# A change to a kernel

A Trainium2 kernel in Tile. Each change is traced through the code before it is run; then its result is given, and at the end why.

## The inputs

From the reference program:

~~~python
D_MODEL = 1024
BATCH = 1
SEQ = 512
DEPTH = 1
CTX_LEN = 256
GRID_W = 64
FOURIER_W = 512
FOURIER_GROUPS = 8
RWKV_W = D_MODEL - FOURIER_W
HEAD = 64
N_HEADS = RWKV_W // HEAD
N_DIR = 2
DECAY_RANK = 64
ICLR_RANK = 64
GATE_RANK = 128
D_FF = 2816
RWKV_PROJ_W = 3 * RWKV_W + N_DIR * DECAY_RANK + N_DIR * ICLR_RANK + GATE_RANK
PROJ_W = FOURIER_W + RWKV_PROJ_W
NORM_EPS = 1e-6
GN_EPS = 64e-5
KK_EPS = 1e-12
N_HEADS_2 = 8
HEAD_DIM = 64
D_ATT = N_HEADS_2 * HEAD_DIM
WIN_ROWS_MAX = 8
WIN_COLS = 16
D_CONV = 512
CONV_WIDTH = 31
N_GROUPS = 4
EXPERTS_PER_GROUP = 8
N_EXPERTS = N_GROUPS * EXPERTS_PER_GROUP
TOP_K_IN_GROUP = 2
D_EXPERT = 512
MOE_BLOCK = 128
NEG_INF = -1e30
Q0 = 0
K0 = Q0 + D_ATT
V0 = K0 + D_ATT
GLU0 = V0 + D_ATT
GA0 = GLU0 + 2 * D_CONV
GB0 = GA0 + D_MODEL
D_IN = GB0 + D_MODEL
_drawn_inputs = setup_inputs
def setup_inputs(seed=0):
    out = dict(first_inputs(seed))
    for name, value in second_inputs(seed + 1).items():
        if name != "x":
            out[name + "_2"] = value
    return out
def setup_inputs(seed=0):
    import zlib
    import numpy as np
    out = dict(_drawn_inputs(seed))
    spreads = {}
    factors = {'ctx': 3.136,
     'c_ctx': 5.579,
     'norm1_g': 2.714,
     'norm2_g': 3.098,
     'decay_w2': 8.0,
     'iclr_a2': 5.759,
     'k_k': 8.0,
     'k_a': 5.389,
     'gn_g': 8.0,
     'gn_b': 8.0,
     'fourier_g': 4.579,
     'ffn_conv_b': 6.745,
     'ctx_2': 3.907,
     'b_mod_2': 6.845,
     'norm_mix_2': 8.0,
     'rpb_2': 8.0,
     'conv_b_2': 8.0,
     'conv_ln_g_2': 8.0,
     'conv_ln_b_2': 8.0,
     'norm_ffn_2': 4.977,
     'b_router_group_2': 8.0,
     'b_router_expert_2': 8.0,
     'final_norm_2': 2.832}
    for name, (base, spread) in spreads.items():
        noise = np.random.default_rng([zlib.crc32(name.encode()), seed]).standard_normal(out[name].shape)
        drawn = base * np.exp(spread * noise) if base else spread * noise
        out[name] = jnp.asarray(drawn.astype(out[name].dtype))
    for name, factor in factors.items():
        out[name] = (out[name] * factor).astype(out[name].dtype)
    return out
~~~

## The kernel

This version passes the check below. Parts that the changes do not touch are left out, as marked.

~~~python
import math
from contextlib import ExitStack
import numpy as np
import concourse.bass as bass
import concourse.tile as tile
from concourse import mybir
from concourse._compat import with_exitstack
F32 = mybir.dt.float32
F32R = mybir.dt.float32r
BF16 = mybir.dt.bfloat16
I32 = mybir.dt.int32
AF = mybir.ActivationFunctionType
OP = mybir.AluOpType
# ... lines 14 to 16 left out
D = 1024
T = 512
TC = 256
# ... lines 20 to 38 left out
def _masks():
# ... lines 40 to 44 left out
    for d, name in ((0, "maska_f"), (1, "maska_b")):
        st = (i < t) if d == 0 else (i > t)
# ... lines 47 to 50 left out
    i = np.arange(128)
    same = lambda s: (i[:, None] // s) == (i[None, :] // s)
    for d, nm in ((0, "f"), (1, "b")):
        tri = (i[:, None] > i[None, :]) if d == 0 else (i[:, None] < i[None, :])
        ms = []
        for s in (16, 32):
            ms.append((same(2 * s) & ~same(s) & tri).astype(np.float32))
        c["lvl_" + nm] = np.concatenate(ms, axis=1)
    c["eye16"] = np.tile(np.eye(16, dtype=np.float32).reshape(1, 256), (128, 1))
    rp = np.ones((128, 8, 65), np.float32)
# ... lines 61 to 63 left out
def _dft():
    k = np.arange(64)
    ang = 2 * np.pi * ((k[:, None] * k[None, :]) % 64) / 64
    C, S = np.cos(ang), np.sin(ang)
    cs = np.zeros((128, 4, 128))
    for g in range(2):
        gs = slice(64 * g, 64 * g + 64)
        for i, a in enumerate((-S, C, S, -C)):
            cs[gs, i, gs] = a
    ang = 2 * np.pi * ((np.arange(128)[:, None] * np.arange(T)[None, :]) % T) / T
# ... lines 74 to 77 left out
    return cs.reshape(128, 512).astype(np.float32), np.ascontiguousarray(
        np.stack([lay(hi), lay(lo)], axis=1)).reshape(128, 2 * 2 * T)
def _att_mask():
    m = np.empty((8, 16, 3, 32), np.float32)
    for var, J in enumerate((0, 1, 3)):
        for c in range(16):
            ck = (0, 8, 24, 32)[J] + np.arange(32)
# ... lines 85 to 87 left out
def _router_constants():
    row = lambda a: np.tile(np.asarray(a, np.float32)[None, :], (128, 1))
    i = np.arange(128)
    return {
        "back": row(64 - np.arange(8)),
        "iota": row(np.arange(256)),
        "steps": row([64 * (j + 1) if j < 7 else 1e9 for j in range(8)]),
        "main": row(64 * np.arange(32)),
# ... lines 96 to 104 stand in the diff
        off[k] = (n, v.shape[1])
        parts.append(v)
        n += v.shape[1]
    return off, np.ascontiguousarray(np.concatenate(parts, axis=1))
def _cols(v):
    v = np.asarray(v).reshape(-1)
    return v.reshape(-1, 128).T
def _vectors(inp):
    taps = lambda w: np.concatenate([_cols(r) for r in np.asarray(w).reshape(-1, np.asarray(w).shape[-1])], axis=1)
# ... lines 114 to 132 left out
_RC_OFF, _RC = _cat(_router_constants())
@with_exitstack
def tile_kernel(ctx, tc, I, out, dump=None, stop=99):
    nc = tc.nc
    pe, dve, act, pool, sp = nc.tensor, nc.vector, nc.scalar, nc.gpsimd, nc.sync
    dump = dump or (lambda n, a: None)
    cst = ctx.enter_context(tc.tile_pool(name="cst", bufs=1))
    ps = ctx.enter_context(tc.tile_pool(name="ps", bufs=1, space=PSUM))
    opened = {}
    def opn(name, side=None):
        p = tc.tile_pool(name=name, bufs=1, side=side, reuse_waits="tile")
        opened[name] = p
        return p.__enter__()
    def cls(*names):
        for n in names or list(opened)[::-1]:
            opened.pop(n).__exit__(None, None, None)
    def bank(tag, bufs, shape=(128, 512)):
        return ps.tile(list(shape), F32, tag=tag, bufs=bufs, name=tag)
# ... lines 151 to 161 left out
    ident = C("ident")
# ... lines 163 to 171 left out
    dram = ctx.enter_context(tc.tile_pool(name="dram", bufs=1, space=bass.MemoryType.DRAM))
# ... lines 173 to 176 left out
        for tb in range(ntok // 128):
# ... lines 178 to 187 left out
    def rstd_bcast(pool_, xk, nk, ntok, dim, eps_col, tag=("nrm", 1), sqb=2):
        p4 = bank(*tag)
        for k in range(nk):
            sq = pool_.tile([128, T], F32, tag="sq", bufs=sqb, name="sq")
            act.activation(like(sq[:, :ntok], xk(k)), xk(k), AF.Square)
            j = k % 4
            pe.matmul(p4[32 * j:32 * j + 32, :ntok], ones32, sq[:, :ntok], start=k < 4, stop=k >= nk - 4,
                      skip_group_check=True)
        s4 = pool_.tile([128, T], F32, tag="sq", bufs=sqb, name="sq")
        act.activation(s4[:, :ntok], p4[:, :ntok], AF.Copy)
        nb = ntok // 128
        pc = bank(*tag)
# ... lines 200 to 217 left out
    def rsqrt_of(pool_, pk, nb, scale, eps_col):
        rc = pool_.tile([128, 2, nb, 2], F32, tag=f"rc{nb}", bufs=2, name="rc")
# ... lines 220 to 231 left out
    def modulated(pool_, xk, ntok, scale, shift, hH, hL, tag=("nrm", 1)):
# ... lines 233 to 239 left out
    class Stream:
        def __init__(self, pool_, src, kt, blk, bufs=2, eng=sp):
# ... lines 242 to 244 left out
        def fetch(self, b):
            w = min(self.blk, self.src.shape[1] - b * self.blk)
            raw = self.pool.tile([128, self.kt, self.blk], F32, tag="wraw", bufs=self.bufs, name="wraw")
            self.eng.dma_start(raw[:, :, :w], self.src[:, b * self.blk:b * self.blk + w].rearrange(
                "(k p) n -> p k n", p=128))
            return raw
        def get(self, m):
            if m in self.have:
                return self.have[m]
            per = self.blk // 128
            if m // per not in self.have.setdefault("raw", {}):
                self.have["raw"] = {m // per: self.fetch(m // per)}
            raw = self.have["raw"][m // per][:, :, (m % per) * 128:(m % per) * 128 + 128]
            H = self.parts.tile([128, self.kt, 128], F32R, tag="wH", bufs=self.pbufs, name="wH")
            L = self.parts.tile([128, self.kt, 128], F32R, tag="wL", bufs=self.pbufs, name="wL")
            act.activation(H, raw, AF.Copy)
            pool.tensor_tensor(L, raw, H.bitcast(F32), op=OP.subtract)
            return H, L
    def dense(o, wHL, k0, k1, hH, hL, start=True, stop=True, off=0):
        H, L = wHL
        n = k1 - k0
        for i, k in enumerate(range(k0, k1)):
            st, en = start and i == 0, stop and i == n - 1
# ... lines 268 to 275 left out
    MOD = cst.tile([128, 2, 2, 48], F32, name="MOD")
    def mods_parts(pool_, b, r, ncol, eng=sp):
        W, bias = ((I["ada_w"], "ada_b"), (I["w_mod_2"], "b_mod_2"))[b]
# ... lines 279 to 290 left out
        pt = bank("nrm", 1)
# ... lines 292 to 299 left out
        for _ in mods_parts(*a):
# ... lines 301 to 309 left out
    def mvec(b, v, which, k):
        i = ("sh1", "sc1", "g1", "sh2", "sc2", "g2").index(which) * 8 + k
        return MOD[:, b, v, i:i + 1]
    SCL = cst.tile([128, 2, 2, 2, 8], F32, name="SCL")
# ... lines 314 to 351 left out
    ws = Stream(inr, I["w_in"], 8, 128)
    ws.pbufs = 1
    ws.have[8] = ws.get(8)
# ... lines 355 to 367 left out
        act.activation(y, x, AF.Copy, scale=cw(1))
# ... lines 369 to 372 left out
    NT = T + TC
    cls("ph0")
    ph2 = opn("ph2")
    ws.parts, ws.pbufs = ph2, 2
    KK = ph2.tile([128, 4, NT], F32, name="KK")
    KS = bank("nrm", 1)[:, :48].rearrange("p (i b h) -> p i b h", i=4, h=2)
    def joint(m):
        if m < 16:
            st = ph2.tile([128, NT], F32, tag="kv", bufs=2, name="kv")
        if 8 <= m < 12:
            sq = ph2.tile([128, NT], F32, tag="sqk", bufs=2, name="sqk")
        w = ws.get(m)
        pc = bank("ch", 2)[:, :TC]
# ... lines 386 to 403 left out
        for b0, nb in ((0, 2), (2, 4)):
            pt = bank("inv", 2)
# ... lines 406 to 414 left out
    rc = rsqrt_of(ph2, KS.rearrange("p i b h -> p (i b) h"), 24, 1.0, 1)
# ... lines 416 to 434 left out
    ws.parts, ws.pbufs = inr, 1
    def late():
        jobs = iter(range(2, 6))
        for i, m in enumerate((0, 1, 2, 3, 4, 5, 6, 7, 18)):
# ... lines 439 to 448 left out
            raw = inr.tile([128, T], F32, tag="st", bufs=2, name="st")
# ... lines 450 to 453 left out
            st = inr.tile([128, T], F32, tag="st", bufs=2, name="st")
# ... lines 455 to 463 left out
    SEG = {}
# ... lines 465 to 467 left out
        bD.append(dram.tile([16, PITCH], F32, name=f"bD{d}"))
# ... lines 469 to 487 left out
    def prep(d, s):
# ... lines 489 to 500 left out
        for src, w, col in ((TW, W2, 0), (AD, A2, 1)):
# ... lines 502 to 505 left out
            for p in range(4):
                x = pp[:, 128 * p:128 * p + 128]
                o = av[:, p, :] if col else sg[:, p, :, 1:]
                act.activation(o, x if col else x.rearrange("p (c t) -> p c t", c=2), AF.Tanh, scale=0.5,
                               bias=half[:, col, 4 * d + p:4 * d + p + 1])
# ... lines 511 to 520 left out
        act.activation(Ef, sg, AF.Exp, scale=-sgn)
        act.activation(Eb, sg, AF.Exp, scale=sgn, bias=bias_c[:, 3:4])
        yield
        PC = rq.tile([128, 4, 2, 1], F32, tag=f"PC{d}", bufs=3, name="PC")
# ... lines 525 to 527 left out
        ex, inc = (slice(0, 64), slice(1, 65)) if d == 0 else (slice(1, 65), slice(0, 64))
        ch = lambda a: a.rearrange("p a (c t) -> p a c t", c=2)
# ... lines 530 to 555 left out
    def scores(d, j):
# ... lines 557 to 563 left out
        for h in range(2):
            hs = slice(64 * h, 64 * h + 64)
            pa = bank("mm", 3).rearrange("p (q a t) -> p q a t", q=4, a=2)
# ... lines 567 to 583 left out
        for h in range(2):
            hs = slice(64 * h, 64 * h + 64)
            pt = bank("mm", 3)[:, :256].rearrange("p (q n) -> p q n", q=4)
# ... lines 587 to 591 left out
    def base(d):
# ... lines 593 to 595 left out
        W = rx.tile([64, 16, 16], F32, tag="Wt", bufs=2, name="Wt")
# ... lines 597 to 619 left out
    def levels(d, j):
# ... lines 621 to 627 left out
        for l, w in enumerate((16, 32)):
# ... lines 629 to 631 left out
            if l:
                pt = bank("inv", 2).rearrange("p (q n) -> p q n", q=4)
# ... lines 634 to 647 left out
            for p in range(4):
                for hs in heads:
                    pe.matmul(pp[hs, p, :], N[:, p, hs], half(X, 1 - d)[:, p], start=True, stop=True,
                              skip_group_check=True)
# ... lines 652 to 660 left out
    def chain(d, j):
# ... lines 662 to 679 left out
        if j < 11:
            if d == 0:
                pc = PC[:, :, c, :]
            else:
                s2, c2 = where(d, j + 1)
                pc = SEG[d, s2][2][:, :, c2, :]
# ... lines 686 to 698 left out
        if s >= 2:
            lc = (t0 - TC) // 64 + c
            py = ps2[:, 1]
            for p in range(4):
                for hs in heads:
                    pe.matmul(py[hs, p, :], GV[hs, p, hs], AR[hs, p, c, 1, :], start=True, stop=False,
                              skip_group_check=True)
                for h, hs in enumerate(heads):
                    pe.matmul(py[hs, p, :], UV[:, p, hs], Ar[:, p, h, :], start=False, stop=True,
                              skip_group_check=True)
# ... lines 709 to 762 left out
    def w_out(pool_, src0, HL, g):
        ws = Stream(pool_, I["w_out"][src0:src0 + 512, :], 4, 128, 1 if g is None else 2)
        ws.pbufs = ws.bufs
        H, L = HL
# ... lines 767 to 802 left out
    def readout(g):
# ... lines 804 to 843 left out
        rc = rsqrt_of(sub, pk, 8, 1.0 / 64, 2)
# ... lines 845 to 903 left out
    for _ in pace[0]:
        pass
    for _ in output(1):
# ... lines 907 to 918 left out
    YH = yp.tile([128, 8, T], F32R, name="YH")
    YL = yp.tile([128, 8, T], F32R, name="YL")
    with tc.tile_pool(name="ffr", bufs=1, side=RIGHT, reuse_waits="tile") as fr, tc.tile_pool(name="ffn", bufs=1, reuse_waits="tile") as fp:
# ... lines 922 to 929 left out
        def up(m):
            raw = fp.tile([128, 8, 128], F32, tag="wu", bufs=3, name="wu")
            sp.dma_start(raw, I["ffn_w_up"][:, 128 * m:128 * m + 128].rearrange("(k p) n -> p k n", p=128))
            H = fp.tile([128, 8, 128], F32R, tag="uH", bufs=2, name="uH")
            L = fp.tile([128, 8, 128], F32R, tag="uL", bufs=2, name="uL")
# ... lines 935 to 940 left out
            act.activation(y, p, AF.Identity, scale=V("ffn_conv_w", 4 * 44 + m), bias=V("ffn_conv_b", m))
            pg, yg = grid(p), grid(y)
            for dy, dx in taps:
                r0, r1, c0, c1 = max(0, -dy), 8 - max(0, dy), max(0, -dx), 64 - max(0, dx)
                o = yg[:, r0:r1, c0:c1]
                dve.scalar_tensor_tensor(o, pg[:, r0 + dy:r1 + dy, c0 + dx:c1 + dx],
                                         V("ffn_conv_w", (3 * (dy + 1) + dx + 1) * 44 + m), o, op0=OP.mult, op1=OP.add)
            return y
        def down(acc, half, i):
            raw = fp.tile([128, 512], F32, tag="wd", bufs=3, name="wd")
            sp.dma_start(raw, I["ffn_w_down"][128 * i:128 * i + 128, 512 * half:512 * half + 512])
            H = fp.tile([128, 512], F32R, tag="dH", bufs=2, name="dH")
            L = fp.tile([128, 512], F32R, tag="dL", bufs=2, name="dL")
            act.activation(H, raw, AF.Copy)
            pool.tensor_tensor(L, raw, H.bitcast(F32), op=OP.subtract)
            for j in range(4):
                cs = slice(128 * j, 128 * j + 128)
                st, en = i == 0, i == 21
                pe.matmul(acc[j], H[:, cs], AH[:, i, :], start=st, stop=False)
                pe.matmul(acc[j], H[:, cs], AL[:, i, :], start=False, stop=False)
                pe.matmul(acc[j], L[:, cs], AH[:, i, :], start=False, stop=en)
        def finish(acc, half):
            for j in range(4):
                m = 4 * half + j
                dve.scalar_tensor_tensor(xT[:, m, :], acc[j], mvec(0, 0, "g2", m), xT[:, m, :], op0=OP.mult, op1=OP.add)
        accs = lambda: [bank(t, n) for t, n in (("inv", 2), ("inv", 2), ("ch", 2), ("ch", 2))]
        acc = accs()
        for i in range(22):
            g, v = up(i), up(22 + i)
            act.activation(g, g, AF.Silu)
# ... lines 971 to 979 left out
        finish(acc, 1)
        dump("x2", xT)
        pb = rstd_bcast(fp, xk, 8, T, D, 0)
        for k in range(8):
            dve.scalar_tensor_tensor(xT[:, k, :], xT[:, k, :], V("final_g", k), pb, op0=OP.mult, op1=OP.mult)
    cls("yp")
# ... lines 986 to 991 stand in the diff
    hL = hpool.tile([128, 8, T], F32R, name="h3L")
    kh, kl = (lambda k: hH[:, k, :]), (lambda k: hL[:, k, :])
    W2 = I["w_in_2"]
    atp = tc.tile_pool(name="attp", bufs=1, reuse_waits="tile")
    ap = atp.__enter__()
    qP = ap.tile([128, 4, 4, 8, 16], F32, name="qP")
# ... lines 998 to 1001 left out
    with tc.tile_pool(name="in2", bufs=1, reuse_waits="tile") as ip:
# ... lines 1003 to 1005 left out
        load_fm(ip, I["ctx_2"], TC, cT)
        modulated(ip, lambda k: cT[:, k, :], TC, lambda k: SCL[:, 1, 1, 0, k:k + 1], lambda k: mvec(1, 1, "sh1", k),
                  lambda k: cH[:, k, :], lambda k: cL[:, k, :])
        modulated(ip, xk, T, lambda k: SCL[:, 1, 0, 0, k:k + 1], lambda k: mvec(1, 0, "sh1", k), kh, kl)
        ws = Stream(ip, W2, 8, 256)
        ck, cl = (lambda k: cH[:, k, :]), (lambda k: cL[:, k, :])
        for m in range(12):
            w = ws.get(m)
            i = m % 4
            p = bank("mm", 3)
            dense(p, w, 0, 8, kh, kl)
            if m >= 4:
                pc = bank("ch", 2)[:, :TC]
                dense(pc, w, 0, 8, ck, cl)
            if m < 4:
                for J in range(4):
                    act.activation(qP[:, i, J], p.rearrange("p (r c) -> p r c", r=8)[:, :, 16 * J:16 * J + 16], AF.Copy)
            elif m < 8:
                act.activation(kT[:, i, :], p, AF.Copy)
                dve.tensor_copy(kC[:, i, :], pc)
            else:
                vc = ip.tile([128, 4, 8, 32], F32, tag="vc", bufs=2, name="vc")
                for J, w0 in enumerate((0, 8, 24, 32)):
                    act.activation(vc[:, J], p.rearrange("p (r c) -> p r c", r=8)[:, :, w0:w0 + 32], AF.Copy)
                vx = ip.tile([128, TC], F32, tag="vx", bufs=2, name="vx")
                dve.tensor_copy(vx, pc)
                vcf = vc.rearrange("p j r c -> p (j r c)")
                for g in range(2):
                    pt = bank("inv", 2)
# ... lines 1035 to 1037 left out
                pt = bank("inv", 2)
# ... lines 1039 to 1048 left out
    with tc.tile_pool(name="att2", bufs=1, reuse_waits="tile") as tp:
        ws = Stream(tp, W2, 8, 256)
# ... lines 1051 to 1055 left out
        def conv(m):
            pa = bank("mm", 3)
            dense(pa, ws.get(12 + m), 0, 8, kh, kl)
            pg = bank("mm", 3)
# ... lines 1060 to 1075 left out
        def attend(i, J, B8):
            var = (0, 1, 1, 2)[J]
            po = bank("ch", 2)[:, :128]
            w0 = (0, 8, 24, 32)[J]
            PT = []
            for h in range(2):
                hs = slice(64 * h, 64 * h + 64)
                p = bank("mm", 3)
# ... lines 1084 to 1087 left out
                L = tp.tile([128, 256], F32, tag="Ls", bufs=2, name="Ls")
                dve.tensor_tensor(L, p[:, :256], B8[h][:, var].rearrange("p r c -> p (r c)"), op=OP.add)
                st = tp.tile([128, 8], F32, tag="st", bufs=4, name="st")
                dve.reduce_max(st[:, 0:1], L, axis=AX.X)
                dve.reduce_max(st[:, 1:2], p[:, 256:], axis=AX.X)
                dve.tensor_scalar(st[:, 2:3], st[:, 0:1], st[:, 1:2], -0.125, op0=OP.max, op1=OP.mult)
                P = tp.tile([128, T], F32, tag="P", bufs=2, name="P")
                act.activation(P[:, :256], L, AF.Exp, scale=0.125, bias=st[:, 2:3], accum_out=st[:, 3:4])
                act.activation(P[:, 256:], p[:, 256:], AF.Exp, scale=0.125, bias=st[:, 2:3], accum_out=st[:, 4:5])
                dve.tensor_tensor(st[:, 5:6], st[:, 3:4], st[:, 4:5], op=OP.add)
                dve.reciprocal(st[:, 6:7], st[:, 5:6])
                dve.tensor_scalar(P, P, st[:, 6:7], None, op0=OP.mult)
                pt = bank("inv", 2)
                for n in range(4):
                    pe.transpose(pt[:, 128 * n:128 * n + 128], P[:, 128 * n:128 * n + 128], ident)
                x = tp.tile([128, 4, 128], F32, tag="PT", bufs=2, name="PT")
                act.activation(x, pt.rearrange("p (n c) -> p n c", n=4), AF.Copy)
                PT.append(x)
            for n in range(4):
                for h in range(2):
                    hs = slice(64 * h, 64 * h + 64)
                    v = Vw[:, i, 2 * J + n, hs] if n < 2 else Vx[:, i, n - 2, hs]
                    pe.matmul(po[hs, :], v, PT[h][:, n, :], start=n == 0, stop=n == 3, skip_group_check=True)
            dve.tensor_copy(ATT[:, i, :].rearrange("p (r c) -> p r c", r=8)[:, :, 16 * J:16 * J + 16],
                            po.rearrange("p (r c) -> p r c", r=8))
        for i in range(4):
            conv(i)
            B8 = []
            for h in range(2):
                b = tp.tile([128, 3, 8, 32], F32, tag="B8", bufs=2, name="B8")
                for var, off in enumerate((16, 8, 0)):
                    pool.tensor_tensor(b[:, var], RB[:, 2 * i + h, :, off:off + 32],
                                       NM[:, var:var + 1, :].to_broadcast([128, 8, 32]), op=OP.add)
                B8.append(b)
            for J in range(4):
# ... lines 1123 to 1128 stand in the diff
        ATH = mp.tile([128, 4, T], F32R, name="ATH")
        ATL = mp.tile([128, 4, T], F32R, name="ATL")
        CH = mp.tile([128, 4, T], F32R, name="CH")
        CL = mp.tile([128, 4, T], F32R, name="CL")
        for i in range(4):
            split(ATH[:, i, :], ATL[:, i, :], ATT[:, i, :])
        mean_w = mp.tile([128, 128], F32, name="mean_w")
        pool.memset(mean_w, 1.0 / 512)
        pm = bank("nrm", 1)
        for i in range(4):
            pe.matmul(pm, mean_w, CY[:, i, :], start=i == 0, stop=i == 3)
        for i in range(4):
            dve.tensor_tensor(CY[:, i, :], CY[:, i, :], pm, op=OP.subtract)
        pb = rstd_bcast(mp, lambda k: CY[:, k, :], 4, T, 512, 0)
        for i in range(4):
            dve.tensor_tensor(CY[:, i, :], CY[:, i, :], pb, op=OP.mult)
            act.activation(CY[:, i, :], CY[:, i, :], AF.Silu, scale=V("conv_ln_g_2", i), bias=V("conv_ln_b_2", i))
            split(CH[:, i, :], CL[:, i, :], CY[:, i, :])
        dump("cy", CY)
        with tc.tile_pool(name="mrw", bufs=1, reuse_waits="tile") as mw:
            wsb = Stream(mw, W2[:, 28 * 128:], 8, 128, bufs=2)
            wsa = Stream(mw, I["w_att_out_2"], 4, 128, bufs=2)
            wsc = Stream(mw, I["w_conv_out_2"], 4, 128, bufs=2)
            for m in range(8):
                p = bank("mm", 3)
                dense(p, wsb.get(m), 0, 8, kh, kl)
                gb = mw.tile([128, T], F32, tag="gb", bufs=2, name="gb")
                act.activation(gb, p, AF.Sigmoid)
                pa = bank("inv", 2)
                dense(pa, wsa.get(m), 0, 4, lambda k: ATH[:, k, :], lambda k: ATL[:, k, :])
                pc = bank("ch", 2)
                dense(pc, wsc.get(m), 0, 4, lambda k: CH[:, k, :], lambda k: CL[:, k, :])
                dve.tensor_tensor(GA[:, m, :], GA[:, m, :], pa, op=OP.mult)
                dve.tensor_tensor(gb, gb, pc, op=OP.mult)
# ... lines 1163 to 1234 stand in the diff
            sq = mw.tile([128, T], F32, tag="sq", bufs=2, name="sq")
            act.activation(sq, x, AF.Square)
            pe.matmul(plg[:36], WR[:, m, :], x, start=m == 0, stop=m == 7)
            j = m % 4
            pe.matmul(psq[32 * j:32 * j + 32], ones32, sq, start=m < 4, stop=m >= 4, skip_group_check=True)
            pt = bank("inv", 2)
            for tb in range(4):
# ... lines 1242 to 1250 stand in the diff
        after(7)
        s4 = mw.tile([128, T], F32, tag="sq", bufs=2, name="sq")
        act.activation(s4, psq, AF.Copy)
        pc = bank("inv", 2)
        for j in range(4):
# ... lines 1256 to 1267 stand in the diff
    dump("xmid", xT)
    if stop <= 6:
        cls()
# ... lines 1271 to 1282 stand in the diff
    def bl(a, n):
        return a[:, :, None].to_broadcast([128, a.shape[1], n])
    def first_max(vals, n, nm):
        mx, eq, m2, oh = small([4], nm + "m"), small([4, n], nm + "e"), small([4], nm + "x"), small([4, n], nm + "o")
        dve.reduce_max(mx, vals, axis=AX.X)
        dve.tensor_tensor(eq, vals, bl(mx, n), op=OP.is_equal)
        dve.tensor_tensor(eq, eq, rc("back")[:, None, :n].to_broadcast([128, 4, n]), op=OP.mult)
        dve.reduce_max(m2, eq, axis=AX.X)
        dve.tensor_tensor(oh, eq, bl(m2, n), op=OP.is_equal)
        return mx, oh
    gm, goh = first_max(LG[:, :, :4], 4, "g")
# ... lines 1294 to 1299 stand in the diff
    dve.reduce_sum(es, em.rearrange("p b g e -> p b e g"), axis=AX.X)
    m1, o1 = first_max(es, 8, "t1")
    e2 = small([4, 8], "e2")
    dve.scalar_tensor_tensor(e2, o1, -1e30, es, op0=OP.mult, op1=OP.add)
    m2, o2 = first_max(e2, 8, "t2")
    exd, dn = small([4], "ex"), small([4], "dn")
    dve.tensor_tensor(exd, m2, m1, op=OP.subtract)
    act.activation(exd, exd, AF.Exp)
    OH = []
    for i, o in enumerate((o1, o2)):
        OH.append(small([4, 4, 8], f"oh{i}"))
        dve.tensor_tensor(OH[i], goh[:, :, :, None].to_broadcast([128, 4, 4, 8]),
                          o[:, :, None, :].to_broadcast([128, 4, 4, 8]), op=OP.mult)
# ... lines 1313 to 1315 left out
    pr = bank("inv", 2)
    for t2 in range(4):
        pe.matmul(pr[:, 128:160], RB16[:, 1], O[:, t2, :], start=t2 == 0, stop=t2 == 3)
    for tb in range(4):
        for t2 in range(tb + 1):
            pe.matmul(pr[:, 32 * tb:32 * tb + 32], RB16[:, 0 if t2 == tb else 1], O[:, t2, :], start=t2 == 0, stop=t2 == tb)
# ... lines 1322 to 1324 left out
    dve.tensor_tensor(big, bl(pr[:, 128:160], 8), rc("steps")[:, None, :].to_broadcast([128, 32, 8]), op=OP.is_gt)
    dve.reduce_sum(nb, big, axis=AX.X)
    dve.tensor_tensor_scan(inc, rc("ones")[:, :32], nb, initial=0.0, op0=OP.mult, op1=OP.add)
    dve.tensor_tensor(base, inc, nb, op=OP.subtract)
    dve.scalar_tensor_tensor(base, base, 64.0, rc("over"), op0=OP.mult, op1=OP.add)
    sl = small([4, 32], "sl")
    dve.scalar_tensor_tensor(sl, RK, 64.0, base[:, None, :].to_broadcast([128, 4, 32]), op0=OP.is_ge, op1=OP.mult)
    dve.tensor_tensor(sl, sl, RK, op=OP.add)
    dve.tensor_tensor(sl, sl, rc("main")[:, None, :].to_broadcast([128, 4, 32]), op=OP.add)
    for i in range(2):
        a = small([4, 32], f"sa{i}")
# ... lines 1336 to 1342 stand in the diff
        r = ex.tile([128, 2, 4], F32, tag="r", bufs=2, name="r")
        dve.tensor_scalar(r, SLF, -256.0 * b, None, op0=OP.add)
        for tb in range(4):
            t = ex.tile([128, 256], F32, tag="t", bufs=2, name="t")
# ... lines 1347 to 1408 stand in the diff
    dve.tensor_tensor(GT[:, 1, :], GT[:, 0, :], exd, op=OP.mult)
    gte, gt2 = small([4, 32], "gte"), small([4, 32], "gt2")
    dve.tensor_tensor(gte, OH[0], bl(GT[:, 0], 32), op=OP.mult)
    dve.tensor_tensor(gt2, OH[1], bl(GT[:, 1], 32), op=OP.mult)
    dve.tensor_tensor(gte, gte, gt2, op=OP.add)
    act.activation(GTE[0], gte, AF.Copy)
    dve.tensor_tensor(GTE[1], gte, GTE[0].bitcast(F32), op=OP.subtract)
    dump("gate", GT)
    ovb, ovf = small([NOV, 32], "ovb"), small([16], "ovf")
    dve.tensor_tensor(ovb, inc[:, None, :].to_broadcast([128, NOV, 32]),
                      rc("iota")[:, :NOV, None].to_broadcast([128, NOV, 32]), op=OP.is_le)
    dve.reduce_sum(ovf[:, :NOV], ovb, axis=AX.X)
    dve.tensor_scalar(ovf[:, :NOV], ovf[:, :NOV], float(NE - 1), None, op0=OP.min)
    dve.tensor_copy(ovf[:, 15:16], inc[:, 31:32])
    dve.tensor_copy(OV, ovf)
    for i in range(2):
        p = bank("inv", 2)
        for tb in range(4):
# ... lines 1427 to 1432 stand in the diff
            for tb in range(4):
# ... lines 1434 to 1451 stand in the diff
        next(h[1])
# ... lines 1453 to 1465 stand in the diff
        eb = nc.values_load(OV[0:1, bass.ds(b, 1)], engines=[ENG.SP], min_val=0, max_val=NE - 1)
        W = {}
        for n, k in (("w_exp_gate_2", 8), ("w_exp_up_2", 8), ("w_exp_down_2", 4)):
            for h in range(2):
                W[n, 0, h] = weight(I[n][bass.ds(eb, 1)].rearrange("e (p k) n -> p (e k n)", k=k)[:, 2048 * h:2048 * h + 2048])
# ... lines 1471 to 1477 stand in the diff
                dve.tensor_scalar(g[:, 64 * i:64 * i + 64], a, GT[:, i, tb:tb + 1], None, op0=OP.mult)
# ... lines 1479 to 1498 stand in the diff
        dve.scalar_tensor_tensor(xr, xr, fs[:, 2:3], FROW, op0=OP.mult, op1=OP.mult)
        sp.dma_start(out[0, 128 * tb:128 * tb + 128, :], xr)
    cls()
def _arrays(inputs):
    A = {}
    A["consts"] = _CONST
    A["masks"] = _MASK
    A["dft_c"], A["dft_t"] = _dft()
    vec = _vectors(inputs)
    A["vecs"] = np.concatenate([vec[k] for k in _VEC_N], axis=1)
    for n in ("x", "ctx", "ctx_2"):
        A[n] = np.asarray(inputs[n])[0]
    for n in ("ada_w", "w_in", "w_out", "ffn_w_up", "ffn_w_down", "w_mod_2", "w_in_2", "w_att_out_2", "w_conv_out_2",
              "w_o_2", "gate_g2", "w_exp_gate_2", "w_exp_up_2", "w_exp_down_2"):
        A[n] = np.asarray(inputs[n])[0]
    rpb = np.asarray(inputs["rpb_2"])[0]
    pad = np.zeros((8, 15, 63), rpb.dtype)
    pad[:, :, 16:47] = rpb
    rows = np.empty((8, 16, 8, 8, 48), rpb.dtype)
    for rq in range(8):
        for c in range(16):
            rows[rq, c] = pad[:, 7 - rq:15 - rq, 15 - c:63 - c]
# ... lines 1521 to 1526 stand in the diff
    A["b_router"] = np.repeat(br[None, :], 128, axis=0)
    A["fnorm_rows"] = np.repeat(np.asarray(inputs["final_norm_2"])[None, :], 128, axis=0)
    for n in ("decay_w2", "iclr_a2"):
        A[n] = np.asarray(inputs[n])[0].reshape(128, 512)
    return {k: np.ascontiguousarray(v) for k, v in A.items()}
def kernel(**inputs):
# ... lines 1533 to 1535 left out
    A = _arrays(inputs)
    I = {k: nc.dram_tensor("in_" + k, v.shape, mybir.dt.from_np(v.dtype), kind="ExternalInput").ap()
         for k, v in A.items()}
    out = nc.dram_tensor("out_0_dram", (1, T, D), F32, kind="ExternalOutput").ap()
    with tile.TileContext(nc, schedule_with_timeline_sim=True) as tc:
        tile_kernel(tc, I, out)
    r = _run(nc, [{"in_" + k: v for k, v in A.items()}], core_ids=[0])
    return r.results[0]["out_0_dram"]
~~~

## The check

Each version is built for the chip and then run in the instruction-level simulator with its race detector on. The run must end, and the outputs must be finite and agree with the reference within bounds. A version can fail by a data race, a semaphore race, a deadlock, NaN or inf, wrong values, a read of memory that it has not written, or a refusal by the build. The simulator fills memory that was never written with NaN and refuses most reads of bytes that still belong to an earlier tile. Tile gives a tile its slot at its first write; tiles of one tag take their slots in the order in which the code first writes them, while other ready work may be reordered; a deadlock over slots is found when the kernel is built.

## Change 1, to the kernel above

~~~diff
--- before.py
+++ after.py
@@ -96,9 +96,11 @@
         "over": row(64 * 31 - 64 * np.arange(32)),
         "slots": (i[:, None] + 128 * np.arange(16)[None, :]).astype(np.float32),
         "slots_over": (2048 + i[:, None] % 64).astype(np.float32),
-        "before": (i[:, None] < i[None, :]).astype(np.float32),
-        "ones": np.ones((128, 128), np.float32),
+        "ones": np.ones((128, 32), np.float32),
     }
+def _rank():
+    i = np.arange(128)
+    return np.concatenate([(i[:, None] < i[None, :]).astype(np.float32), np.ones((128, 128), np.float32)], axis=1)
 def _cat(d):
     off, parts, n = {}, [], 0
     for k, v in d.items():
@@ -986,6 +988,42 @@
     dump("x3", xT)
     if stop <= 5:
         return
+    NE, NOV, NW = 32, 15, 10
+    mc = opn("moec")
+    GROW = mc.tile([128, D], F32, name="GROW")
+    RC = mc.tile([128, _RC.shape[1]], F32, name="RC")
+    sp.dma_start(RC, I["rconst"])
+    WR = mc.tile([128, 8, 36], F32, name="WR")
+    sp.dma_start(WR, I["w_router"])
+    CB = mc.tile([128, 36], F32, name="CB")
+    sp.dma_start(CB, I["b_router"])
+    PS = mc.tile([128, 2, 8], F32, name="PS")
+    RB16 = mc.tile([128, 2, 128], BF16, name="RB16")
+    pool.dma_start(RB16.rearrange("p a n -> p (a n)"), I["rank"])
+    def rc(n):
+        o, w = _RC_OFF[n]
+        return RC[:, o:o + w]
+    def router_constants():
+        for hf in range(2):
+            pt = bank("inv", 2)
+            for k in range(4):
+                pe.transpose(pt[:, 128 * k:128 * k + 128], mvec(1, 0, "g2", 4 * hf + k).to_broadcast([128, 128]), ident)
+            act.activation(GROW[:, 512 * hf:512 * hf + 512], pt, AF.Copy)
+        md = dram.tile([2, 8, 128], F32, name="md")
+        sh = MOD[:, 1, 0, 24:32]
+        for v, a in enumerate((SCL[:, 1, 0, 1, :], sh)):
+            pt = bank("inv", 2)
+            pe.transpose(pt[:8, :128], a, ident)
+            st = mc.tile([8, 128], F32, tag="st8", bufs=1, name="st8")
+            act.activation(st, pt[:8, :128], AF.Copy)
+            sp.dma_start(md[v], st)
+            sp.dma_start(PS[:, v], md[v].rearrange("j q -> (j q)").rearrange("(p k) -> p k", k=8))
+        pc = bank("inv", 2)
+        for k in range(8):
+            pe.matmul(pc[:, :36], sh[:, k:k + 1].to_broadcast([128, 128]), WR[:, k, :], start=k == 0, stop=k == 7)
+        dve.tensor_tensor(CB, CB, pc[:, :36], op=OP.add)
+        for k in range(8):
+            dve.tensor_scalar(WR[:, k, :], WR[:, k, :], SCL[:, 1, 0, 1, k:k + 1], None, op0=OP.mult)
     hp_ = tc.tile_pool(name="h2p", bufs=1, reuse_waits="tile")
     hpool = hp_.__enter__()
     hH = hpool.tile([128, 8, T], F32R, name="h3H")
@@ -1123,6 +1161,8 @@
                 attend(i, J, B8)
                 if J % 2:
                     gate_a(2 * i + J // 2)
+            if i == 2:
+                router_constants()
     atp.__exit__(None, None, None)
     dump("att", ATT)
     with tc.tile_pool(name="mrg", bufs=1, reuse_waits="tile") as mp:
@@ -1163,72 +1203,41 @@
                 dve.tensor_tensor(GA[:, m, :], gb, GA[:, m, :], op=OP.add)
     hp_.__exit__(None, None, None)
     g3p.__exit__(None, None, None)
-    NE, NOV, NW = 32, 15, 9
     mo = opn("moe")
     XM = mo.tile([128, 4, D], F32, name="XM")
-    GROW = mo.tile([128, D], F32, name="GROW")
-    RC = mo.tile([128, _RC.shape[1]], F32, name="RC")
-    sp.dma_start(RC, I["rconst"])
-    WR = mo.tile([128, 8, 36], F32, name="WR")
-    sp.dma_start(WR, I["w_router"])
-    CB = mo.tile([128, 36], F32, name="CB")
-    sp.dma_start(CB, I["b_router"])
-    PS = mo.tile([128, 2, 8], F32, name="PS")
-    RB16 = mo.tile([128, 2, 128], BF16, name="RB16")
     RS = mo.tile([128, 2, 4], F32, name="RS")
     SLF = mo.tile([128, 2, 4], F32, name="SLF")
     GT = mo.tile([128, 2, 4], F32, name="GT")
     GTE = [mo.tile([128, 4, 32], F32R, name=f"GTE{i}") for i in range(2)]
     OV = mo.tile([128, 16], I32, name="OV")
+    LG = mo.tile([128, 4, 36], F32, name="LG")
     mwp = opn("moew")
     WLOAD = {}
     def fetch(P):
-        get = lambda n, e, k, h: weight(I[n][e].rearrange("(p k) n -> p (k n)", k=k)[:, 2048 * h:2048 * h + 2048])
         W = WLOAD[P] = {}
+        def get(n, e, k, h):
+            W[n, e % 2, h] = weight(I[n][e].rearrange("(p k) n -> p (k n)", k=k)[:, 2048 * h:2048 * h + 2048])
         for e in (2 * P, 2 * P + 1):
             for h in range(2):
                 for n in ("w_exp_gate_2", "w_exp_up_2"):
-                    W[n, e % 2, h] = get(n, e, 8, h)
+                    get(n, e, 8, h)
+                    yield
         for h in range(2):
             for e in (2 * P, 2 * P + 1):
-                W["w_exp_down_2", e % 2, h] = get("w_exp_down_2", e, 4, h)
+                get("w_exp_down_2", e, 4, h)
+                yield
     def weight(src):
         w = mwp.tile([128, 2048], F32, tag="we", bufs=NW, name="we")
         sp.dma_start(w, src)
         return w
-    def rc(n):
-        o, w = _RC_OFF[n]
-        return RC[:, o:o + w]
     with tc.tile_pool(name="wow", bufs=1, side=RIGHT, reuse_waits="tile") as mw:
-        for hf in range(2):
-            pt = bank("inv", 2)
-            for k in range(4):
-                pe.transpose(pt[:, 128 * k:128 * k + 128], mvec(1, 0, "g2", 4 * hf + k).to_broadcast([128, 128]), ident)
-            act.activation(GROW[:, 512 * hf:512 * hf + 512], pt, AF.Copy)
-        md = dram.tile([2, 8, 128], F32, name="md")
-        sh = MOD[:, 1, 0, 24:32]
-        for v, a in enumerate((SCL[:, 1, 0, 1, :], sh)):
-            pt = bank("inv", 2)
-            pe.transpose(pt[:8, :128], a, ident)
-            st = mw.tile([8, 128], F32, tag="st8", bufs=2, name="st8")
-            act.activation(st, pt[:8, :128], AF.Copy)
-            sp.dma_start(md[v], st)
-            sp.dma_start(PS[:, v], md[v].rearrange("j q -> (j q)").rearrange("(p k) -> p k", k=8))
-        pc = bank("inv", 2)
-        for k in range(8):
-            pe.matmul(pc[:, :36], sh[:, k:k + 1].to_broadcast([128, 128]), WR[:, k, :], start=k == 0, stop=k == 7)
-        dve.tensor_tensor(CB, CB, pc[:, :36], op=OP.add)
-        for k in range(8):
-            dve.tensor_scalar(WR[:, k, :], WR[:, k, :], SCL[:, 1, 0, 1, k:k + 1], None, op0=OP.mult)
-        pool.tensor_copy(RB16[:, 0], rc("before"))
-        pool.tensor_copy(RB16[:, 1], rc("ones"))
         MH = mw.tile([128, 8, T], F32R, name="MH")
         ML = mw.tile([128, 8, T], F32R, name="ML")
         for m in range(8):
             split(MH[:, m, :], ML[:, m, :], GA[:, m, :])
         ws = Stream(mw, I["w_o_2"], 8, 128)
-        ws.get(0)
-        fetch(0)
+        fetching = fetch(0)
+        w = ws.get(0)
         psq, plg = bank("nrm", 1), bank("ch", 2)
         def after(m):
             x = xT[:, m, :]
@@ -1242,9 +1251,12 @@
                 pe.transpose(pt[:, 128 * tb:128 * tb + 128], x[:, 128 * tb:128 * tb + 128], ident)
             act.activation(XM[:, :, 128 * m:128 * m + 128], pt.rearrange("p (b n) -> p b n", b=4), AF.Copy)
         for m in range(8):
-            w = ws.have.pop(0) if m in ws.have else ws.get(m)
             p = bank("mm", 3)
             dense(p, w, 0, 8, lambda k: MH[:, k, :], lambda k: ML[:, k, :])
+            if m < 7:
+                w = ws.get(m + 1)
+            for _ in range(2 if m < 4 else 1):
+                next(fetching, None)
             dve.scalar_tensor_tensor(xT[:, m, :], p, mvec(1, 0, "g1", m), xT[:, m, :], op0=OP.mult, op1=OP.add)
             if m:
                 after(m - 1)
@@ -1256,12 +1268,13 @@
             pe.matmul(pc[:, j:j + 1], s4[:, 128 * j:128 * j + 128], sum32[:, :1], start=True, stop=True)
         act.activation(RS[:, 0], pc[:, :4], AF.Sqrt, scale=1.0 / D, bias=bias_c[:, 0:1])
         dve.reciprocal(RS[:, 1], RS[:, 0])
-        LT = mw.tile([36, T], F32, name="LT")
+        for _ in fetching:
+            pass
+        LT = mw.tile([128, T], F32, tag="sq", bufs=2, name="sq")[:36]
         dve.tensor_copy(LT, plg[:36])
         pl = bank("inv", 2)[:, :144].rearrange("p (b n) -> p b n", b=4)
         for j in range(4):
             pe.transpose(pl[:, j, :], LT[:, 128 * j:128 * j + 128], ident[:36, :36])
-        LG = mo.tile([128, 4, 36], F32, name="LG")
         dve.tensor_tensor(LG, pl, RS[:, 1, :, None].to_broadcast([128, 4, 36]), op=OP.mult)
         dve.tensor_tensor(LG, LG, CB[:, None, :].to_broadcast([128, 4, 36]), op=OP.add)
     g2p.__exit__(None, None, None)
@@ -1271,12 +1284,9 @@
         return
     ex = opn("ex", "right")
     rstd = RS[:, 1]
+    SB = ex.tile([128, 2, T], F32, name="SB")
+    SLO = ex.tile([128, 2, 4], F32, name="SLO")
     HT = [ex.tile([128, 4, 8, 128], F32R, name=f"HT{i}") for i in range(2)]
-    for tb in range(4):
-        x = XM[:, tb, :].rearrange("p (q k) -> p k q", k=8)
-        act.activation(HT[0][:, tb], x, AF.Identity, scale=rstd[:, tb:tb + 1])
-        dve.scalar_tensor_tensor(HT[1][:, tb], x, rstd[:, tb:tb + 1], HT[0][:, tb].bitcast(F32), op0=OP.mult,
-                                 op1=OP.subtract)
     rt = opn("rt", "right")
     def small(shape, nm, dt=F32):
         return rt.tile([128] + list(shape), dt, name=nm)
@@ -1294,6 +1304,12 @@
     ge, gs = small([4, 4], "ge"), small([4], "gs")
     dve.tensor_tensor(ge, LG[:, :, :4], bl(gm, 4), op=OP.subtract)
     act.activation(ge, ge, AF.Exp)
+    for tb in range(4):
+        x = XM[:, tb, :].rearrange("p (q k) -> p k q", k=8)
+        act.activation(HT[0][:, tb], x, AF.Identity, scale=rstd[:, tb:tb + 1])
+        t = rt.tile([128, 8, 128], F32, tag="nt", bufs=2, name="nt")
+        act.activation(t, x, AF.Identity, scale=rstd[:, tb:tb + 1])
+        pool.tensor_tensor(HT[1][:, tb], t, HT[0][:, tb].bitcast(F32), op=OP.subtract)
     em, es = small([4, 4, 8], "em"), small([4, 8], "es")
     dve.tensor_tensor(em, LG[:, :, 4:].rearrange("p b (g e) -> p b g e", g=4),
                       goh[:, :, :, None].to_broadcast([128, 4, 4, 8]), op=OP.mult)
@@ -1336,7 +1352,6 @@
         dve.tensor_tensor(a, OH[i], sl, op=OP.mult)
         dve.reduce_sum(SLF[:, i], a, axis=AX.X)
     dump("slot", SLF)
-    SB = ex.tile([128, 2, T], F32, name="SB")
     XT = [xT[:, 4 * i:4 * i + 4, :].rearrange("p a (h n) -> p (a h) n", h=2) for i in range(2)]
     def tokens_of(b):
         S = ex.tile([128, 4, 256], F32R, tag="S", bufs=1, name="S")
@@ -1347,62 +1362,7 @@
             dve.tensor_scalar(t, rc("iota"), r[:, 0, tb:tb + 1], None, op0=OP.is_equal)
             dve.scalar_tensor_tensor(S[:, tb], rc("iota"), r[:, 1, tb:tb + 1], t, op0=OP.is_equal, op1=OP.add)
         return S
-    def dispatch(x, S, n):
-        for k in range(8):
-            p = bank("mm", 3)[:, :n]
-            for tb in range(4):
-                for i in range(2):
-                    pe.matmul(p, HT[i][:, tb, k, :], S[:, tb, :n], start=tb + i == 0, stop=tb + i == 4)
-            act.activation(x[:, k, :n], p, AF.Identity, scale=PS[:, 0, k:k + 1], bias=PS[:, 1, k:k + 1])
-    def hidden(x, W, q):
-        pg = bank("inv", 2)
-        for k in range(8):
-            c = slice(512 * (k % 4), 512 * (k % 4) + 512)
-            for n, o in (("w_exp_gate_2", slice(0, 64)), ("w_exp_up_2", slice(64, 128))):
-                pe.matmul(pg[o], x[:, k, :], W[n, q, k // 4][:, c], start=k == 0, stop=k == 7, skip_group_check=True)
-        g = ex.tile([128, 512], F32, tag="g", bufs=2, name="g")
-        act.activation(g[64:], pg[:64], AF.Silu)
-        dve.tensor_tensor(g[64:], g[64:], pg[64:], op=OP.mult)
-        yield
-        pa = bank("nrm", 1)
-        for k in range(4):
-            pe.transpose(pa[:, 64 * k:64 * k + 64], g[64:, k::4], ident[64:, 64:])
-        AT = ex.tile([128, 4, 64], F32, tag="AT", bufs=3, name="AT")
-        act.activation(AT, pa[:, :256].rearrange("p (k t) -> p k t", k=4), AF.Copy)
-        yield AT
-    def results(AT, W, gc):
-        n = 64 * len(AT)
-        py = [bank("ch", 2) for _ in range(2)]
-        for k in range(4):
-            for hf in range(2):
-                c = slice(1024 * (k % 2) + 512 * hf, 1024 * (k % 2) + 512 * hf + 512)
-                for q, a in enumerate(AT):
-                    pe.matmul(py[hf][64 * q:64 * q + 64], a[:, k, :], W["w_exp_down_2", q, k // 2][:, c], start=k == 0,
-                              stop=k == 3, skip_group_check=True)
-        H = ex.tile([128, D], F32R, tag="YH", bufs=1, name="YH")
-        L = ex.tile([128, D], F32R, tag="YL", bufs=1, name="YL")
-        for hf in range(2):
-            c = slice(512 * hf, 512 * hf + 512)
-            y = ex.tile([128, 512], F32, tag="y", bufs=2, name="y")
-            dve.scalar_tensor_tensor(y[:n], py[hf][:n], gc, GROW[:n, c], op0=OP.mult, op1=OP.mult)
-            act.activation(H[:n, c], y[:n], AF.Copy)
-            pool.tensor_tensor(L[:n, c], y[:n], H[:n, c].bitcast(F32), op=OP.subtract)
-        return H, L
-    def combine(HL, n, ids, each=lambda tb: None):
-        St = ex.tile([128, T], F32R, tag="St", bufs=2, name="St")
-        t = ex.tile([128, T], F32, tag="tc", bufs=1, name="tc")
-        dve.tensor_scalar(t[:n], SB[:n, 0], ids[:n], None, op0=OP.is_equal)
-        dve.scalar_tensor_tensor(St[:n], SB[:n, 1], ids[:n], t[:n], op0=OP.is_equal, op1=OP.add)
-        for tb in range(4):
-            for hf in range(2):
-                c = slice(512 * hf, 512 * hf + 512)
-                po = bank("mm", 3)
-                for i in range(2):
-                    pe.matmul(po, St[:n, 128 * tb:128 * tb + 128], HL[i][:n, c], start=i == 0, stop=i == 1)
-                dve.tensor_tensor(XM[:, tb, c], XM[:, tb, c], po, op=OP.add)
-            each(tb)
     S = tokens_of(0)
-    dispatch(XT[0], S, 256)
     dve.reduce_sum(gs, ge, axis=AX.X)
     dve.scalar_tensor_tensor(dn, exd, 1.0, gs, op0=OP.add, op1=OP.mult)
     dve.reciprocal(GT[:, 0, :], dn)
@@ -1427,6 +1387,65 @@
             pe.matmul(p[:, 128 * tb:128 * tb + 128], SLF[:, i, tb:tb + 1].to_broadcast([128, 128]), ident, start=True,
                       stop=True)
         act.activation(SB[:, i], p, AF.Copy)
+    cls("rt")
+    e2p = opn("ex2", "right")
+    def dispatch(x, S, n):
+        for k in range(8):
+            p = bank("mm", 3)[:, :n]
+            for tb in range(4):
+                for i in range(2):
+                    pe.matmul(p, HT[i][:, tb, k, :], S[:, tb, :n], start=tb + i == 0, stop=tb + i == 4)
+            act.activation(x[:, k, :n], p, AF.Identity, scale=PS[:, 0, k:k + 1], bias=PS[:, 1, k:k + 1])
+            yield
+    def hidden(x, W, q, step=False):
+        pg = bank("inv", 2)
+        for k in range(8):
+            c = slice(512 * (k % 4), 512 * (k % 4) + 512)
+            for n, o in (("w_exp_gate_2", slice(0, 64)), ("w_exp_up_2", slice(64, 128))):
+                pe.matmul(pg[o], x[:, k, :], W[n, q, k // 4][:, c], start=k == 0, stop=k == 7, skip_group_check=True)
+            if step and k < 7:
+                yield
+        g = e2p.tile([128, 512], F32, tag="g", bufs=2, name="g")
+        act.activation(g[64:], pg[:64], AF.Silu)
+        dve.tensor_tensor(g[64:], g[64:], pg[64:], op=OP.mult)
+        yield
+        pa = bank("nrm", 1)
+        for k in range(4):
+            pe.transpose(pa[:, 64 * k:64 * k + 64], g[64:, k::4], ident[64:, 64:])
+        AT = e2p.tile([128, 4, 64], F32, tag="AT", bufs=3, name="AT")
+        act.activation(AT, pa[:, :256].rearrange("p (k t) -> p k t", k=4), AF.Copy)
+        yield AT
+    def results(AT, W, gc):
+        n = 64 * len(AT)
+        py = [bank("ch", 2) for _ in range(2)]
+        for k in range(4):
+            for hf in range(2):
+                c = slice(1024 * (k % 2) + 512 * hf, 1024 * (k % 2) + 512 * hf + 512)
+                for q, a in enumerate(AT):
+                    pe.matmul(py[hf][64 * q:64 * q + 64], a[:, k, :], W["w_exp_down_2", q, k // 2][:, c], start=k == 0,
+                              stop=k == 3, skip_group_check=True)
+        H = e2p.tile([128, D], F32R, tag="YH", bufs=1, name="YH")
+        L = e2p.tile([128, D], F32R, tag="YL", bufs=1, name="YL")
+        for hf in range(2):
+            c = slice(512 * hf, 512 * hf + 512)
+            y = e2p.tile([128, 512], F32, tag="y", bufs=2, name="y")
+            dve.scalar_tensor_tensor(y[:n], py[hf][:n], gc, GROW[:n, c], op0=OP.mult, op1=OP.mult)
+            act.activation(H[:n, c], y[:n], AF.Copy)
+            pool.tensor_tensor(L[:n, c], y[:n], H[:n, c].bitcast(F32), op=OP.subtract)
+        return H, L
+    def combine(HL, n, ids, each=lambda tb: None):
+        St = e2p.tile([128, T], F32R, tag="St", bufs=2, name="St")
+        t = e2p.tile([128, T], F32, tag="tc", bufs=1, name="tc")
+        dve.tensor_scalar(t[:n], SB[:n, 0], ids[:n], None, op0=OP.is_equal)
+        dve.scalar_tensor_tensor(St[:n], SB[:n, 1], ids[:n], t[:n], op0=OP.is_equal, op1=OP.add)
+        for tb in range(4):
+            for hf in range(2):
+                c = slice(512 * hf, 512 * hf + 512)
+                po = bank("mm", 3)
+                for i in range(2):
+                    pe.matmul(po, St[:n, 128 * tb:128 * tb + 128], HL[i][:n, c], start=i == 0, stop=i == 1)
+                dve.tensor_tensor(XM[:, tb, c], XM[:, tb, c], po, op=OP.add)
+            each(tb)
     def gates(S, b):
         p = bank("nrm", 1)
         for q in range(2):
@@ -1434,18 +1453,24 @@
                 for i in range(2):
                     pe.matmul(p[:, 2 * q:2 * q + 2], S[:, tb, 128 * q:128 * q + 128],
                               GTE[i][:, tb, 4 * b + 2 * q:4 * b + 2 * q + 2], start=tb + i == 0, stop=tb + i == 4)
-        gc = ex.tile([128, 2], F32, tag="gc", bufs=2, name="gc")
+        gc = e2p.tile([128, 2], F32, tag="gc", bufs=2, name="gc")
         for h in range(2):
             dve.tensor_copy(gc[64 * h:64 * h + 64], p[64 * h:64 * h + 64, h:4:2])
         return gc
     gc, last = {0: gates(S, 0)}, None
     for P in range(NE // 2):
         if P + 1 < NE // 2:
-            fetch(P + 1)
+            for _ in fetch(P + 1):
+                pass
         W = WLOAD.pop(P)
         b = P // 2
         x = lambda q: XT[b % 2][:, :, 128 * (P % 2) + 64 * q:128 * (P % 2) + 64 * q + 64]
-        h = [hidden(x(q), W, q) for q in range(2)]
+        h = [hidden(x(q), W, q, P + q == 0) for q in range(2)]
+        if P == 0:
+            d = dispatch(XT[0], S, 256)
+            next(d)
+            for k in range(7):
+                next(d), next(h[0])
         next(h[0])
         if last:
             combine(*last)
@@ -1453,13 +1478,13 @@
         a0 = next(h[0])
         if P % 2 and b + 1 < NE // 4:
             S = tokens_of(b + 1)
-            dispatch(XT[(b + 1) % 2], S, 256)
+            for _ in dispatch(XT[(b + 1) % 2], S, 256):
+                pass
             gc[b + 1] = gates(S, b + 1)
         a1 = next(h[1])
         o = P % 2
         last = results((a0, a1), W, gc[b][:, o:o + 1]), 128, rc("slots")[:, P:P + 1]
     combine(*last)
-    SLO = ex.tile([128, 2, 4], F32, name="SLO")
     dve.tensor_scalar(SLO, SLF, -64.0 * NE, None, op0=OP.add)
     nblk = nc.values_load(OV[0:1, 15:16], min_val=0, max_val=NOV)
     with tc.For_i(0, nblk, 1) as b:
@@ -1471,7 +1496,7 @@
         S = ex.tile([128, 4, 256], F32R, tag="S", bufs=1, name="S")
         pg = bank("nrm", 1)
         for tb in range(4):
-            t, g = [ex.tile([128, 256], F32, tag="t", bufs=2, name="t") for _ in range(2)]
+            t, g = [e2p.tile([128, 256], F32, tag="t", bufs=2, name="t") for _ in range(2)]
             for i in range(2):
                 a = t[:, 64 * i:64 * i + 64]
                 dve.tensor_scalar(a, rc("iota")[:, :64], SLO[:, i, tb:tb + 1], None, op0=OP.is_equal)
@@ -1479,20 +1504,23 @@
             dve.tensor_tensor(S[:, tb, :64], t[:, :64], t[:, 64:128], op=OP.add)
             for i in range(2):
                 pe.matmul(pg[:64, :1], g[:, 64 * i:64 * i + 64], ones32[:, :1], start=tb + i == 0, stop=tb + i == 4)
-        gb = ex.tile([128, 2], F32, tag="gc", bufs=2, name="gc")
+        gb = e2p.tile([128, 2], F32, tag="gc", bufs=2, name="gc")
         dve.tensor_copy(gb[:64, :1], pg[:64, :1])
-        dispatch(XT[0], S, 64)
+        for _ in dispatch(XT[0], S, 64):
+            pass
         h = hidden(XT[0][:, :, :64], W, 0)
         next(h)
         combine(results((next(h),), W, gb[:64, :1]), 64, rc("slots_over"))
         dve.tensor_scalar(SLO, SLO, -64.0, None, op0=OP.add)
         dve.tensor_scalar(rc("slots_over"), rc("slots_over"), 64.0, None, op0=OP.add)
-    FROW = ex.tile([128, D], F32, name="FROW")
+    cls("ex2", "ex")
+    fn = opn("fin", "right")
+    FROW = fn.tile([128, D], F32, name="FROW")
     sp.dma_start(FROW, I["fnorm_rows"])
     for tb in range(4):
         xr = XM[:, tb, :]
-        fs = ex.tile([128, 4], F32, tag="fs", bufs=2, name="fs")
-        sq = ex.tile([128, D], F32, tag="fsq", bufs=1, name="fsq")
+        fs = fn.tile([128, 4], F32, tag="fs", bufs=2, name="fs")
+        sq = fn.tile([128, D], F32, tag="fsq", bufs=2, name="fsq")
         act.activation(sq, xr, AF.Square, accum_out=fs[:, 0:1])
         act.activation(fs[:, 1:2], fs[:, 0:1], AF.Sqrt, scale=1.0 / D, bias=bias_c[:, 0:1])
         dve.reciprocal(fs[:, 2:3], fs[:, 1:2])
@@ -1521,6 +1549,7 @@
     A["rpb_rows"] = rows.reshape(128, 8, 8, 48)
     A["att_mask"] = _att_mask()
     A["rconst"] = _RC
+    A["rank"] = _rank()
     wr = np.concatenate([np.asarray(inputs["w_router_group_2"])[0], np.asarray(inputs["w_router_expert_2"])[0]], axis=1)
     A["w_router"] = wr.reshape(8, 128, 36).transpose(1, 0, 2)
     br = np.concatenate([np.asarray(inputs["b_router_group_2"])[0], np.asarray(inputs["b_router_expert_2"])[0]])
~~~

### Trace

1. The hunks, in diff order.
   - `_router_constants` drops "before" and shrinks "ones" to 32 columns. `_rank` is a new [128,256] array.
   - A new pool `moec` holds GROW, RC, WR, CB, PS, RB16 and st8. `NW` goes from 9 to 10. `router_constants()` is called after attention trip `i == 2`.
   - In `moe`, LG is allocated early. `fetch` becomes a generator.
   - The `wow` block loses the router preparation. `w` is fetched one step ahead, and LT takes tag "sq".
   - HT is filled later, through tag "nt", with the subtraction on pool. SB and SLO are allocated at the head of `ex`.
   - "rt" is closed before the experts, and `ex2` is opened. `dispatch` and `hidden` become stepped generators.
   - The overflow loop uses `e2p`. The final norm uses pool `fin`. `A["rank"]` is added.

2. Constants. RB16 was cast from `rc("before")` and `rc("ones")`. It now comes from `pool.dma_start(RB16..., I["rank"])`, fp32 to bf16. The Trainium skill's DMA page ties a casting DMA to GpSimd, which is the engine used. Half 0 is i<j and half 1 is ones, as the rank matmuls expect (`RB16[:, 0 if t2 == tb else 1]`). `A["rank"] = _rank()` makes the input exist. The printed use of "ones" is `rc("ones")[:, :32]`, exactly 32 columns wide. No printed line reads "before".

3. Does `router_constants()` read values not yet written? It reads `mvec(1,0,"g2",..)`, `SCL[:,1,0,1,:]` and `MOD[:,1,0,24:32]`. The old reads stood in the `wow` block. Between the new call and that place the printed text holds the i=3 trip, `mrg` and `mrw`, and none of it writes MOD or SCL. The bodies of `conv` and `gate_a` are partly left out, but both stand in the `att2` block. WR, CB and RC are loaded by DMA at the pool's opening. PS is read from `md` after `md[v]` is written, through one tracked DRAM tile. With bufs=1, the second `st` takes its slot after the first DMA has read it. WR is scaled after the CB matmul has read it. The call's banks are "inv" with bufs 2, and each is evacuated by the next line or group, so attention's "inv" tiles rotate with them.

4. Pool stack. `moec` opens before `h2p` on the default side. `hp_` and the attention pools close above it, and `moe` and `moew` then open over it. `ex`, `rt`, `ex2` and `fin` are on the right: `cls("rt")` pops the top one, `cls("ex2", "ex")` pops in nested order, and the final `cls()` walks `opened` backwards through fin, moew, moe, moec. The openings of `g2p` and `g3p` are left out. They close around pools that the passing code already nests, and nothing new on the right opens inside them.

5. Does anything read an `rt` tile after `cls("rt")`? The small tiles include gm, goh, es, exd, dn, OH, sl, inc, gte and ovf. `inc` goes into OV before the close, and gte goes into GTE, which lives in `moe`. OH is read only by the gate products above. Later code reads SLF, GT, GTE, OV and PS, plus SB and HT, which lie in `ex`. `tokens_of` uses `ex` tags r, t and S. This closes at the placement of SB, SLO and HT.

6. The `fetch` count. Yields: 2 experts × 2 halves × 2 names = 8, plus 4 downs, 12 in all. The loop advances 2 for m=0..3 (8) and 1 for m=4..7 (4), and `for _ in fetching` ends it. `W[n, e % 2, h]` is filled before each yield, and `WLOAD[0]` exists from the first `next`. At P=0 all 12 entries are present. Slots: weights 0..9 take ten slots. Number 10 (second-half down) waits for number 0, gate e0 h0, read by `hidden` k=0..3. Can that circle? `hidden` needs numbers 0..7 only. Its other input, dispatch, needs HT, S and PS, none behind a later weight. Number 12 needs the release of 2, which `hidden` q=0 reads at k=4..7. Number 18 needs 8, read in `results(0)`, whose own weights 8..11 need only 0 and 1 released. No cycle. The w_o stream's DMAs share the SP engine, but the first blocked weight is requested at m=6, after `ws.get(7)` in that same trip.

7. The w_o loop. `w = ws.get(0)` precedes m=0. Trip m computes with `w`, then takes `ws.get(m + 1)` if m<7. At m=7 `w` is block 7. `get` does not store H and L, so nothing stale is returned. LT is a [128,512] tile sliced to 36 rows. With "sq" at two slots, s4 holds one, and LT takes the slot of sq(7), whose last reader is the psq matmul issued before s4. Writes and transposes touch only rows 0..35.

8. HT. `t` and HT[0] both come from x·rstd on ScalarE, one stored as F32R and one as F32. Pool subtracts in SBUF, so no PSUM operand reaches GpSimd. The sum HT[0]+HT[1] equals the old value. With "nt" at two buffers, the third `t` waits on the first subtraction. HT's first reader, `dispatch`, comes later.

9. The interleave. h[0] has `step=True` (P+q == 0). `next(d)` writes x[:,0]. Trip k=0: `next(d)` writes x[:,1], and `next(h[0])` multiplies k=0. Trip 3: x[:,4] is written and k=3 multiplied. Trip 6: x[:,7] is written and k=6 multiplied. `d` has now yielded 8 times and h[0] 7, so no StopIteration arises. The following `next(h[0])` does k=7 and g. Each k is written before it is read. The accumulator pg sits in an "inv" bank, while dispatch uses "mm". Could a start in between clear pg's bits? The skill's PSUM page confines clearing to one bank and the written quadrants. Dispatch's banks differ, and pg's halves are partitions 0-63 and 64-127. `step` is false for q=1.

10. S at P=0 is still `tokens_of(0)`, and `gates(S, 0)` only reads it. The next S is built at P=1, with the bufs=1 slot released after dispatch. xT is overwritten by dispatch only after every `after(m)` has read it.

11. Overflow and final norm. `t, g` take two e2p slots per tb. S stays in `ex`, and the plain `hidden` yields twice, matching `next(h)` and `next(h)`. FROW is loaded after `ex` closes, and `fsq` with two buffers only adds rotation.

12. Space. In `wow`, the weights grow 8192 bytes, while LT saves 2048 and RC saves 896 (224 columns). In attention `moec` adds about 8 KiB: GROW 4096, RC about 1.5 KiB, WR 1152, the rest small. The totals include pools left out (cst, conv tiles), so they cannot be formed. They look near the limit but show no overrun.

13. Weighing. No printed line produces a fault. The riskiest new access is the stepped `hidden` reading XT[0] while dispatch still writes it, closed by `next(d)` standing one k ahead. Remaining doubt lies in the unseen space totals during attention. The forecast is that the version should run to the end with matching output.

Verdict before the run: it passes the check (chance of passing: 80 in 100).

### Result

The version passed the check.

## Why change 1 passed

A near version was refused by the build:

~~~text
ValueError: I-15029: Engine Pool is invalid for TensorScalarPtr instruction. Must be DVE. A scalar_tensor_tensor runs only on the Vector engine (DVE), and the compiler refuses the program. Use nc.vector.scalar_tensor_tensor
  line 1569, in kernel: tile_kernel(tc, I, out)
  line 1310, in tile_kernel: pool.scalar_tensor_tensor(HT[1][:, tb], x, rstd[:, tb:tb + 1], HT[0][:, tb].bitcast(F32), op0=OP.mult,
~~~

From that version to this one:

~~~diff
--- before.py
+++ after.py
@@ -1308,6 +1308,7 @@
         x = XM[:, tb, :].rearrange("p (q k) -> p k q", k=8)
         act.activation(HT[0][:, tb], x, AF.Identity, scale=rstd[:, tb:tb + 1])
-        pool.scalar_tensor_tensor(HT[1][:, tb], x, rstd[:, tb:tb + 1], HT[0][:, tb].bitcast(F32), op0=OP.mult,
-                                 op1=OP.subtract)
+        t = rt.tile([128, 8, 128], F32, tag="nt", bufs=2, name="nt")
+        act.activation(t, x, AF.Identity, scale=rstd[:, tb:tb + 1])
+        pool.tensor_tensor(HT[1][:, tb], t, HT[0][:, tb].bitcast(F32), op=OP.subtract)
     em, es = small([4, 4, 8], "em"), small([4, 8], "es")
     dve.tensor_tensor(em, LG[:, :, 4:].rearrange("p b (g e) -> p b g e", g=4),
~~~

The place closest to a refusal is the low half of HT. The kernel before the change built it with `dve.scalar_tensor_tensor(HT[1][:, tb], x, rstd[:, tb:tb + 1], ...)`. The change moves that subtraction to the Pool engine.

The near version kept the fused instruction and changed only its engine: `pool.scalar_tensor_tensor(HT[1][:, tb], x, ...)`. The build stopped there: "Engine Pool is invalid for TensorScalarPtr instruction. Must be DVE." The rule comes from that message: a `scalar_tensor_tensor` runs only on the Vector engine.

The passing version splits the work. `act.activation(t, x, AF.Identity, scale=rstd[:, tb:tb + 1])` forms the product in the `nt` tile, and `pool.tensor_tensor(HT[1][:, tb], t, HT[0][:, tb].bitcast(F32), op=OP.subtract)` has two tensor inputs and no per-partition scalar. That form on Pool was accepted. All three tiles lie in SBUF, so the Trainium skill's ban on PSUM operands for GpSimd is kept too. HT[0] is the same product stored as F32R, so HT[1] still holds its remainder.

The stepped `hidden` also holds in this run: `next(d)` writes block k+1 of x before `next(h[0])` multiplies block k. Versions without that lead are not run.

On a chip. No chip run of this version is shown, and a pass in the simulator leaves that open.

The trace in hindsight. Step 8 came nearest to the deciding line: "Pool subtracts in SBUF, so no PSUM operand reaches GpSimd". It tested the memory and the value, but not whether the instruction itself is allowed on Pool, which is what the near version failed on. Step 13 ranked the interleave as the riskiest access and did not name this line.

One sentence of step 5 is false: OH is not read only by the gate products, since `dve.tensor_tensor(a, OH[i], sl, op=OP.mult)` reads it for the slots too. That line also stands before `cls("rt")`, so the step's conclusion holds. The recounts agree: 12 weights with the first blocked one at m=6, 8 yields of `d` against 7 of `h[0]`, and 224 columns or 896 bytes saved.

Step 4, on `g2p` and `g3p`, and step 12, on the space total, rested on left-out lines. Step 3 passed over the unseen bodies of `conv` and `gate_a`. The pass settles the pool nesting and the space for the build.

To carry over. When a change moves an instruction from `dve` to `pool`, check that the instruction kind itself is allowed on Pool, as well as where its operands lie: here `scalar_tensor_tensor` was refused, and an activation followed by `pool.tensor_tensor` was accepted.
